# Two-layer modulated trunk with convolution, recurrence, attention and feed-forward branches

A Trainium2 kernel in Tile, and a series of changes to it. Each change is traced through the code, then its result is given.

Each layer runs a gated convolution, a gated recurrence over four heads, attention in two head pairs and a grouped feed-forward part. Matmul weights come by DMA into `rawt` or, for the first `modulation` calls, into `stage`, and `split_cols` turns them into a high and a low part, on the scalar and the vector engine, in one of the `NW = 3` slots of `wR`; inside `four_slots` the first split goes to two `ao` regions, so that four weight pairs can be held at once. `gemm` multiplies such a pair by split activations with three matmuls per contraction tile into one PSUM bank, once for each of the two column ranges in `HALF`. Generators interleave independent work: `weave` runs one core step and one `fill` step in turn, and `spread` inserts steps of `modulation`. Accesses to the same bytes are kept in the order in which the code writes them, while slot rotation and arena regions decide which bytes each step uses.

## The inputs

The reference program's inputs, by name, type and shape:

~~~text
x_prompt: float32 [1, 128, 1024]
x_sample: float32 [1, 512, 1024]
cache_k: float32 [1, 2, 128, 4, 2, 64]
cache_v: float32 [1, 2, 128, 4, 128]
state_hgrn: float32 [1, 2, 2, 4, 128, 128]
c: float32 [1, 1024]
c_ctx: float32 [1024]
w_mod: float32 [2, 1024, 6144]
b_mod: float32 [2, 6144]
norm1: float32 [2, 1024]
norm2: float32 [2, 1024]
w_in: float32 [2, 1024, 8192]
conv_w: float32 [2, 31, 512]
conv_b: float32 [2, 512]
conv_ln_g: float32 [2, 512]
conv_ln_b: float32 [2, 512]
hgrn_lb: float32 [2, 2, 512]
hgrn_norm: float32 [2, 128]
q_norm: float32 [2, 64]
k_norm: float32 [2, 64]
lambda_qk: float32 [2, 4, 64]
subln: float32 [2, 128]
w_branch: float32 [2, 1536, 1024]
w_out: float32 [2, 1024, 1024]
w_ffn_in: float32 [2, 1024, 5632]
w_ffn_out: float32 [2, 2816, 1024]
~~~

## The kernel

This version passes the check below. Parts that the changes do not touch are left out, as marked.

~~~python
import itertools
import math
from contextlib import ExitStack, contextmanager
from functools import partial
import concourse.bass as bass
import concourse.tile as tile
from concourse import mybir
from concourse._compat import with_exitstack
F32 = mybir.dt.float32
F32R = mybir.dt.float32r
I32 = mybir.dt.int32
U8 = mybir.dt.uint8
AF = mybir.ActivationFunctionType
ALU = mybir.AluOpType
AX = mybir.AxisListType
P = 128
NT = 640
KD = 8
DEPTH = 2
HALF = (slice(0, 256), slice(256, 640))
FF_GROUPS = (4, 2, 4, 4, 4, 4)
TAPS_PREP, TAPS_TILE = (10, 10, 8), 4
RAW = 2048
WSL = 1024
PK_BMOD, PK_N1, PK_N2, PK_CW, PK_CB, PK_LG, PK_LB, PK_HN, PK_SL = 0, 48, 56, 64, 188, 192, 196, 200, 201
PK_LAYER = 202
PK_HLB = DEPTH * PK_LAYER
PK_C = PK_HLB + 16
PK_COLS = PK_C + 16
RW_Q, RW_K, RW_L, RW_COLS = 0, 64, 128, 384
class Arena:
    G = 16
    def __init__(self, ap, cols):
        self.put(ap, cols)
    def put(self, ap, cols):
        assert not any(getattr(self, "busy", ()))
        self.ap, self.n, self.unit = ap, cols // self.G, NT // self.G
        self.freed = [0] * self.n
        self.busy = [False] * self.n
        self.clock = 0
    def alloc(self, cols, at=None):
        need = -(-cols // self.G)
        best = None
        run = 0
        for i in range(self.n):
            run = 0 if self.busy[i] else run + 1
            if run >= need and ((self.n - 1 - i) % self.unit == 0 or (at == 1 and need > self.unit)):
                s = i - need + 1
                t = max(self.freed[s : i + 1]) if at is None else at * s
                if best is None or t < best[0]:
                    best = (t, s)
        assert best is not None, ("arena full", cols, "".join("#" if b else "." for b in self.busy))
        s = best[1]
        for i in range(s, s + need):
            self.busy[i] = True
        return Region(self, s, need, self.ap[:, s * self.G : s * self.G + cols])
    def alloc2(self, cols):
        rs = [self.alloc(cols) for _ in range(2)]
        return sorted(rs, key=lambda r: r.s)
    def block(self, count, cols):
        r = self.alloc(count * cols, 1)
        n = cols // self.G
        return [Region(self, r.s + i * n, n, r.ap[:, i * cols : (i + 1) * cols]) for i in range(count)]
class Region:
    def __init__(self, arena, s, n, ap):
        self.arena, self.s, self.n, self.ap = arena, s, n, ap
    def free(self):
        a = self.arena
        a.clock += 1
        for i in range(self.s, self.s + self.n):
            assert a.busy[i]
            a.busy[i] = False
            a.freed[i] = a.clock
# ... lines 74 to 99 left out
):
    nc = tc.nc
    V, S, T, G = nc.vector, nc.scalar, nc.tensor, nc.gpsimd
    cpool = ctx.enter_context(tc.tile_pool(name="cpool", bufs=1))
    spool = ctx.enter_context(tc.tile_pool(name="spool", bufs=3))
    pspool = ctx.enter_context(tc.tile_pool(name="pspool", bufs=1, space=bass.MemoryType.PSUM))
    dpool = ctx.enter_context(tc.tile_pool(name="dpool", bufs=1, space=bass.MemoryType.DRAM))
    NW = 3
    wR = cpool.tile([P, NW, 2, WSL], F32R, name="wR")
    oR_cols = 14 * NT
    oR = cpool.tile([P, oR_cols], F32R, name="oR")
    cpad = cpool.tile([P, KD, 12], F32R, name="cpad")
    rawt = cpool.tile([P, 2, RAW], F32, name="rawt")
    ur = cpool.tile([P, 5, NT], F32, name="ur")
    ident = cpool.tile([P, P], F32, name="ident")
    ones = cpool.tile([P, P], F32, name="ones")
    junk = cpool.tile([P, P], F32, name="junk")
    masks = cpool.tile([P, 7, P], U8, name="masks")
    pk = cpool.tile([P, PK_COLS], F32, name="pk")
    modt = [cpool.tile([P, 48, 2], F32, name=f"modt{l}") for l in range(DEPTH)]
    modd = [cpool.tile([P, 4, KD, 2], F32, name=f"modd{l}") for l in range(DEPTH)]
    hlb = cpool.tile([P, DEPTH, 3, 8], F32, name="hlb")
    lps = [cpool.tile([P, 16], F32, name=f"lps{l}") for l in range(DEPTH)]
    AF_COLS, AX_COLS = 13280, KD * NT
    af = Arena(None, 0)
    ax = Arena(cpool.tile([P, AX_COLS], F32, name="aX"), AX_COLS)
    ao = Arena(oR, oR_cols)
    class Scope:
        def __init__(self, name, side):
            self.stack = ExitStack()
            self.name = name
            self.pool = self.stack.enter_context(tc.tile_pool(name=name, bufs=1, side=side, reuse_waits="tile"))
        def tile(self, shape, dt, name):
            return self.pool.tile(shape, dt, name=f"{name}_{self.name}")
        def close(self):
            self.stack.close()
    gd = [dpool.tile([P, KD, NT], F32, name=f"gd{i}") for i in range(2)]
    ga = [dpool.tile([P, KD, NT], F32, name=f"ga{i}") for i in range(2)]
    gg = [dpool.tile([P, 4, NT], F32, name=f"gg{i}") for i in range(2)]
    xd = dpool.tile([P, KD, NT], F32, name="xd")
    psum = pspool.tile([P, 8, 512], F32, name="psum")
    class Ring:
        def __init__(self):
            self.sets = []
            self.i = 0
        def use(self, sets):
            self.sets = sets
        def next(self):
            self.i += 1
            return self.sets[self.i % len(self.sets)]
    gring, wring, tring, mring = Ring(), Ring(), Ring(), Ring()
    def banks(kind):
        pairs = lambda *bs: [psum[:, b : b + 2] for b in bs]
        singles = lambda *bs: [psum[:, b] for b in bs]
        if kind == "gemm":
            gring.use(singles(0, 1, 2, 3))
            wring.use(pairs(4, 6))
            tring.use(pairs(4, 6))
        elif kind == "attention":
            gring.use(singles(0, 1, 6, 7))
            tring.use(pairs(2))
        elif kind == "scores":
            gring.use(singles(0, 1))
            tring.use(pairs(2))
            wring.use(pairs(4, 6))
        elif kind == "recurrence":
            gring.use(singles(0, 1, 2))
            wring.use(pairs(4, 6))
            tring.use(pairs(6))
            mring.use(singles(3))
        else:
            gring.use(singles(0, 1, 2, 4, 5))
            wring.use(pairs(6))
            tring.use(pairs(6))
            mring.use(singles(3))
    ctr = {"raw": 0, "wr": 0, "u": 0, "t": 0}
    tc.cur_priority = 1000000
    @contextmanager
    def prio(offset):
        p = tc.cur_priority
        tc.cur_priority = p - offset
        yield
        tc.cur_priority = p + 1
    def hp():
        return prio(20000)
    def flat(pair):
        return pair.rearrange("p b n -> p (b n)")[:, :NT]
    def f32(ap):
        return ap.bitcast(F32)
    def small(n, dt=F32):
        return spool.tile([P, n], dt, tag=f"small{n}_{dt}", name="small", bufs=4 if n <= 8 else 2)
    def next_u():
        ctr["u"] += 1
        return ur[:, ctr["u"] % 3]
    def next_t():
        ctr["t"] += 1
        return ur[:, 3 + ctr["t"] % 2]
    def load_raw(src, n, at=None):
        if at is None:
            ctr["raw"] += 1
            at = rawt[:, ctr["raw"] % 2, :n]
        dst = at
        if len(src.shape) == 3:
            dst = at.rearrange("p (a b) -> p a b", a=src.shape[1])
        with hp():
            nc.sync.dma_start(dst, src)
        return at
    def split_cols(raw3):
        K, c = raw3.shape[1], raw3.shape[2]
        if wx:
            parts = [r.ap[:, : K * c] for r in wx.pop()]
        else:
            ctr["wr"] += 1
            parts = [wR[:, ctr["wr"] % NW, i, : K * c] for i in range(2)]
        hi, lo = [x.rearrange("p (k c) -> p k c", k=K) for x in parts]
        with hp():
            S.copy(hi, raw3)
            V.tensor_tensor(out=lo, in0=raw3, in1=f32(hi), op=ALU.subtract)
        return [(hi[:, k], lo[:, k]) for k in range(K)]
    wx = []
    @contextmanager
    def four_slots():
        rs = [ao.alloc(WSL) for _ in range(2)]
        wx.append(rs)
        yield
        for r in rs:
            r.free()
    def split_act(src, hi, lo):
        S.copy(hi, src)
        return V.tensor_tensor(out=lo, in0=src, in1=f32(hi), op=ALU.subtract)
    def sub(wk, c):
        return [(h[:, c * P : (c + 1) * P], l[:, c * P : (c + 1) * P]) for h, l in wk]
    def gemm(wk, ak, hf):
        sl = HALF[hf]
        ps = gring.next()[:, : sl.stop - sl.start]
        n = len(wk)
        for k in range(n):
            (wh, wl), (ah, al) = wk[k], ak[k]
            for q, (w, a) in enumerate(((wh, ah), (wh, al), (wl, ah))):
                T.matmul(ps, lhsT=w, rhs=a[:, sl], start=k == 0 and q == 0, stop=k == n - 1 and q == 2)
        return ps, sl
    def gemm_tm(wk, ak, i):
        ps = gring.next()[:, :256]
        n = len(wk)
        sl = slice(i * P, (i + 1) * P)
        for k in range(n):
            (wh, wl), (ah, al) = wk[k], ak[k]
            for q, (a, w) in enumerate(((ah, wh), (ah, wl), (al, wh))):
                T.matmul(ps, lhsT=a[:, sl], rhs=w, start=k == 0 and q == 0, stop=k == n - 1 and q == 2)
        return ps
    def panel8(src):
        raw = load_raw(src, RAW).rearrange("p (k c) -> p k c", k=KD)
        return [split_cols(raw[:, :, c * P : (c + 1) * P]) for c in range(2)]
    def panel_tm(src):
        raw = load_raw(src, RAW).rearrange("p (k c) -> p k c", k=KD)
        return split_cols(raw[:, 0:4]) + split_cols(raw[:, 4:8])
    def panel_wide(src, K):
        raw = load_raw(src, K * 512).rearrange("p (k c) -> p k c", k=K)
        out = []
        n = WSL // K
        for c in range(0, 512, n):
            wk = split_cols(raw[:, :, c : c + n])
            out += [sub(wk, i) for i in range(n // P)]
        return out
    def rsqrt(dst, var, n):
        ti, t, hx = [spool.tile([P, n], dt, tag=f"rs{i}_{n}", name="rs", bufs=2) for i, dt in enumerate((I32, F32, F32))]
        V.tensor_scalar(out=ti, in0=var.bitcast(I32), scalar1=1, scalar2=None, op0=ALU.logical_shift_right)
        V.tensor_scalar(out=dst.bitcast(I32), in0=ti, scalar1=-1, scalar2=0x5F3759DF, op0=ALU.mult, op1=ALU.add)
        V.tensor_scalar(out=hx, in0=var, scalar1=-0.5, scalar2=None, op0=ALU.mult)
        for _ in range(3):
            V.tensor_tensor(out=t, in0=dst, in1=dst, op=ALU.mult)
            V.tensor_tensor(out=t, in0=t, in1=hx, op=ALU.mult)
            V.scalar_tensor_tensor(out=dst, in0=t, scalar=1.5, in1=dst, op0=ALU.add, op1=ALU.mult)
# ... lines 273 to 287 left out
    def streams(sl):
        out = []
        if sl.start < P:
            out.append((0, slice(sl.start, P)))
        out.append((1, slice(max(sl.start, P), sl.stop)))
        return out
    with hp():
        nc.sync.dma_start(pk, params)
    V.memset(ones, 1.0)
# ... lines 297 to 305 left out
    def pkl(l, c0, n=1):
        return pk[:, l * PK_LAYER + c0 : l * PK_LAYER + c0 + n]
    def modulation(l, v, stage=None):
        bank = mring.next()
        ps = bank[:8]
        for i in range(2):
            for half in range(2):
                raw = load_raw(wmod[l, 2 * v + i, half], RAW, None if stage is None else stage[2 * i + half])
                for q in range(2):
                    wk = split_cols(raw.rearrange("p (k c) -> p k c", c=512)[:, 2 * q : 2 * q + 2])
                    for kk in range(2):
                        k = half * 4 + q * 2 + kk
                        for j, w in enumerate(wk[kk]):
                            T.matmul(ps, lhsT=cpad[:, k, 4 - 4 * i : 12 - 4 * i], rhs=w, start=i == 0 and k == 0 and j == 0, stop=i == 1 and k == 7 and j == 1)
                yield
        ev = next_t()
        S.copy(ev[:8, :512], ps)
        for b in range(4):
            T.transpose(bank[:, b * 8 : (b + 1) * 8], ev[:8, b * P : (b + 1) * P], ident[:8, :8])
        mt = small(32)
        V.tensor_copy(mt, bank[:, :32])
# ... lines 327 to 330 left out
    def mod_finish(l, v, j=0, n=8):
        c = 8 * v + j
        dst = modt[l][:, c : c + n, :]
        bm = pkl(l, PK_BMOD + c, n)
        V.tensor_tensor(out=dst, in0=dst, in1=bm.unsqueeze(2).to_broadcast([P, n, 2]), op=ALU.add)
        if v in (1, 4):
            nm = pkl(l, (PK_N1 if v == 1 else PK_N2) + j, n)
            V.scalar_tensor_tensor(out=modd[l][:, 0 if v == 1 else 2, j : j + n], in0=dst, scalar=1.0, in1=nm.unsqueeze(2).to_broadcast([P, n, 2]), op0=ALU.add, op1=ALU.mult)
        if v in (2, 5):
            V.tensor_scalar(out=modd[l][:, 1 if v == 2 else 3, j : j + n], in0=dst, scalar1=0.5, scalar2=None, op0=ALU.mult)
    def mod_vectors(*regs):
        out, *cb = [r.ap for r in regs[:3]]
        stage = [r.ap for r in regs[3:]]
        for s in range(2):
# ... lines 345 to 347 left out
            V.tensor_scalar(out=cb[s], in0=cb[s], scalar1=0.5, scalar2=None, op0=ALU.mult)
        for i, (l, v) in enumerate([(0, 5)] + [(1, v) for v in range(6)]):
            for j in range(0, 8, 2):
                w = load_raw(wmodT[i, j // 2], RAW, stage[j // 2 % 2])
                for q in range(2):
                    if q:
                        yield
                    for s in range(2):
                        V.tensor_tensor_reduce(
                            out=out, in0=w[:, q * 1024 : (q + 1) * 1024], in1=cb[s], scale=1.0, scalar=0.0,
                            op0=ALU.mult, op1=ALU.add, accum_out=modt[l][:, 8 * v + j + q, s : s + 1])
                mod_finish(l, v, j, 2)
                yield
        for r in regs:
            r.free()
    def drain(gen):
        for _ in gen:
            pass
    def weave(core, fill, late=iter(())):
        for x in core:
            take(fill, 1)
            if x == "end":
                for _ in fill:
                    take(late, 2)
                drain(late)
    def spread(fill, other, lead=0):
        for n, _ in enumerate(fill, -lead):
            yield
            if n >= 0 and n % 4 == 3:
                take(other, 1)
    def take(gen, n):
        for _ in range(n):
            next(gen, None)
    h_act = []
    def open_h(name):
        sc = Scope(name, "left")
        hR = sc.tile([P, 2, KD, NT], F32R, "hR")
        h_act[:] = [(hR[:, 0, k, :], hR[:, 1, k, :]) for k in range(KD)]
        return sc
    def open_arena(name, side, cols):
        sc = Scope(name, side)
        af.put(sc.tile([P, cols], F32, "aF"), cols)
        return sc
    class SqSum:
        def __init__(self, ring, s):
            self.s = s
            self.n = [0, 0]
            self.ring = ring
        def add(self, src, hf):
            sl = HALF[hf]
            n = sl.stop - sl.start
            if self.n[hf] == 0:
                S.activation(self.s[:, sl], src[:, sl], AF.Square)
            else:
                sq = self.ring()
                S.activation(sq[:, :n], src[:, sl], AF.Square)
                V.tensor_tensor(out=self.s[:, sl], in0=self.s[:, sl], in1=sq[:, :n], op=ALU.add)
            self.n[hf] += 1
    def make_h(xs, sq, l, which, hf):
        sc = modd[l][:, 0 if which == 0 else 2]
        sh = modt[l][:, 0:8] if which == 0 else modt[l][:, 24:32]
        sl = HALF[hf]
        with hp():
            pb = stat_rstd(sq.s, sl, 1.0 / 1024, 1e-6)
        for j in range(KD):
            t = next_t()[:, : sl.stop - sl.start]
            hi, lo = h_act[j]
            for s, ss in streams(sl):
                tt = t[:, ss.start - sl.start : ss.stop - sl.start]
                pp = pb[:, ss.start - sl.start : ss.stop - sl.start]
                V.scalar_tensor_tensor(out=tt, in0=xs[j][:, ss], scalar=sc[:, j, s : s + 1], in1=pp, op0=ALU.mult, op1=ALU.mult)
                S.activation(hi[:, ss], tt, AF.Identity, bias=sh[:, j, s : s + 1])
                last = V.scalar_tensor_tensor(out=lo[:, ss], in0=tt, scalar=sh[:, j, s : s + 1], in1=f32(hi[:, ss]), op0=ALU.add, op1=ALU.subtract)
        return last
    def layer_params(l):
# ... lines 423 to 429 left out
        V.tensor_reduce(out=sm, in_=l4[:, :, 0], axis=AX.X, op=ALU.add)
        lq.free()
        S.activation(sm, sm, AF.Exp)
        V.tensor_tensor(out=lp[:, 0:1], in0=sm[:, 1:2], in1=sm[:, 0:1], op=ALU.subtract)
# ... lines 434 to 438 left out
    def rope_tables(l):
# ... lines 440 to 448 left out
        for w in range(2):
            ge = gains[:, w * 64 : (w + 1) * 64].rearrange("p (d t) -> p d t", t=2)
            C = rope[:, w, 0].rearrange("p i (d t) -> p i d t", t=2)
            Sn = rope[:, w, 1].rearrange("p i (d t) -> p i d t", t=2)
            for t in range(2):
# ... lines 454 to 458 left out
                else:
                    V.tensor_tensor(out=Sn[:, :, :, t], in0=sinT, in1=gb2, op=ALU.mult)
        tmp.free()
        return reg, rope, gains
    def lower_bounds():
# ... lines 464 to 475 left out
        for l in range(DEPTH):
            lb = small(8)
            if l == 0:
                V.tensor_tensor(out=lb, in0=e[:, 0:8], in1=e[:, 0:8], op=ALU.subtract)
            else:
                V.tensor_tensor(out=lb, in0=e[:, 0:8], in1=e[:, 8:16], op=ALU.add)
                V.tensor_tensor(out=lb, in0=lb, in1=e[:, 0:8], op=ALU.subtract)
            V.tensor_scalar(out=hlb[:, l, 0], in0=lb, scalar1=-0.5, scalar2=0.5, op0=ALU.mult, op1=ALU.add)
            V.tensor_tensor(out=hlb[:, l, 1], in0=hlb[:, l, 0], in1=lb, op=ALU.add)
            V.tensor_scalar(out=hlb[:, l, 2], in0=hlb[:, l, 0], scalar1=-1.0, scalar2=None, op0=ALU.mult)
    def ev_tanh(dst):
        def f(ps, sl):
            with hp():
                S.activation(dst[:, sl], ps, AF.Tanh, scale=0.5)
        return f
    def ev_silu2(dst):
        def f(ps, sl):
            with hp():
                S.activation(dst[:, sl], ps, AF.Tanh, scale=0.5)
                V.scalar_tensor_tensor(out=dst[:, sl], in0=dst[:, sl], scalar=1.0, in1=ps, op0=ALU.add, op1=ALU.mult)
        return f
    def tiles_g(jobs, lead=False):
        i = 0
        if lead:
            with four_slots():
                loaded = [(load(), evs) for load, evs in jobs[:2]]
                for hf in range(2):
                    for tiles, evs in loaded:
                        for wk, (ev, ak) in zip(tiles, evs):
                            ev(*gemm(wk, ak, hf))
                            yield
            i = 2
        for load, evs in jobs[i:]:
            for wk, (ev, ak) in zip(load(), evs):
                for hf in range(2):
                    ev(*gemm(wk, ak, hf))
                    yield
    def run_tiles(jobs, lead=False):
        drain(tiles_g(jobs, lead))
    def pan8(src):
        return lambda: panel8(src)
    CW = 688
    CO = 655
    def conv_gemm(l, lead):
        reg = af.alloc(5 * CW, 1)
        pads = [reg.ap[:, (j + 1) * CW : (j + 1) * CW + 685] for j in range(4)]
        accs = [reg.ap[:, j * CW : j * CW + CO] for j in range(4)]
        for j in range(4):
            for a, b in ((0, 15), (143, 158), (670, 685)):
                G.memset(pads[j][:, a:b], 0.0)
        ts = [next_u() for _ in range(2)]
        def ev_glu(j):
            t = ts[j % 2]
            def f(ps, sl):
                with hp():
                    for s, ss in streams(sl):
                        o = ss.start + (15 if s == 0 else 30)
                        V.scalar_tensor_tensor(
                            out=pads[j][:, o : o + ss.stop - ss.start], in0=t[:, ss], scalar=1.0,
                            in1=ps[:, ss.start - sl.start : ss.stop - sl.start], op0=ALU.add, op1=ALU.mult)
            return f
        jobs = []
        for q in range(2):
            jobs.append((pan8(win[l, 2 * q]), [(ev_tanh(ts[0]), h_act), (ev_tanh(ts[1]), h_act)]))
            jobs.append((pan8(win[l, 2 * q + 1]), [(ev_glu(2 * q), h_act), (ev_glu(2 * q + 1), h_act)]))
        run_tiles(jobs, lead)
        return reg, pads, accs
    def conv_taps(l, pads, accs):
        def w(j, t):
            return pkl(l, PK_CW + j * 31 + t)
        for j in range(4):
            V.tensor_scalar(out=accs[j], in0=pads[j][:, 0:CO], scalar1=w(j, 0), scalar2=lps[l][:, 4 + j : 5 + j], op0=ALU.mult, op1=ALU.add)
            for t in range(1, 31):
                V.scalar_tensor_tensor(out=accs[j], in0=pads[j][:, t : t + CO], scalar=w(j, t), in1=accs[j], op0=ALU.mult, op1=ALU.add)
                yield
    def behind(ins, gen, n):
        with tc.issue_after(ins.ins):
            take(gen, n)
    def conv_norm(l, reg, accs):
# ... lines 555 to 580 left out
    def conv_swish(l, reg, accs, out):
        for j in range(4):
# ... lines 583 to 586 left out
            V.scalar_tensor_tensor(out=u, in0=u, scalar=1.0, in1=xc, op0=ALU.add, op1=ALU.mult)
            hi = ao.alloc(NT)
            lo = ao.alloc(NT)
            split_act(u, hi.ap, lo.ap)
            out.append((hi, lo))
            if j == 3:
                reg.free()
            yield
    def hgrn_v(l, out):
        for pn in range(2):
            wk = panel_tm(win[l, 4 + pn])
            pr = af.alloc2(NT)
            out += pr
            for i in range(5):
                ps = gemm_tm(wk, h_act, i)
                with hp():
                    S.copy(both(pr)[:, :, i * P : (i + 1) * P], ps.rearrange("p (h c) -> p h c", h=2))
                yield
    def hgrn_gemm(l, hb, h):
        hb["q", h] = af.alloc(NT)
        hb["t", h] = af.alloc2(NT)
        u = next_u()
        tb, tf = [r.ap for r in hb["t", h]]
        yield from tiles_g([
            (pan8(win[l, 6 + 2 * h]), [(ev_silu2(hb["q", h].ap), h_act), (ev_tanh(tf), h_act)]),
            (pan8(win[l, 7 + 2 * h]), [(ev_silu2(u), h_act), (ev_tanh(tb), h_act)]),
        ])
        nc.sync.dma_start(gg[l][:, h, :], u)
    def both(rs, B=None):
        a = rs[0].ap
        (ps, pn), (_, n) = a.ap
        d = rs[1].ap.offset - a.offset
        if B is None:
            dims = [(d, 2), (1, n)]
        else:
            dims = [(2 * B, n // (2 * B)), (d + B, 2), (1, B)]
        return bass.AP(a.tensor, a.offset, [(ps, pn), *dims])
    def hgrn_core(l, h, vs, hb, bo):
# ... lines 625 to 640 left out
        A = af.alloc(NT)
# ... lines 642 to 649 left out
        def mix(lev):
            B = 1 << lev
            kc = kcs[lev % 2].ap
            S.copy(kc.rearrange("p (n b e) -> p n b e", b=2, e=B), both(gk, B))
            return kc
        kc = mix(0)
        for lev in range(7):
            B = 1 << lev
# ... lines 658 to 673 left out
            if lev == 6:
                o = spool.tile([P, 10], F32, tag="tend", name="tend", bufs=2).rearrange("p (d n) -> p d n", d=2)
# ... lines 676 to 741 left out
    def token_norm(ot, scale, eps):
        ss = small(5)
        for c in range(5):
            S.activation(junk, ot[:, c * P : (c + 1) * P], AF.Square, accum_out=ss[:, c : c + 1])
        var = small(5)
        V.tensor_scalar(out=var, in0=ss, scalar1=scale, scalar2=eps, op0=ALU.mult, op1=ALU.add)
        r = small(5)
        rsqrt(r, var, 5)
        o3 = ot.rearrange("p (c e) -> p c e", e=P)
        V.tensor_tensor(out=o3, in0=o3, in1=r.unsqueeze(2).to_broadcast([P, 5, P]), op=ALU.mult)
    def attn_views(reg):
        q3 = reg.ap[:, : 2 * NT].rearrange("p (h t) -> p h t", h=2)
        k3 = reg.ap[:, 2 * NT : 2 * NT + 1536].rearrange("p (h t) -> p h t", h=2)
        v3 = reg.ap[:, 2 * NT + 1536 :].rearrange("p (i c) -> p i c", i=6)
        return q3, k3, v3
    def attn_qk(l, p, w, tabs):
# ... lines 758 to 780 left out
        for i in range(4):
            C = rope[:, w, 0, i].unsqueeze(1).to_broadcast([P, 4, 64])
# ... lines 783 to 797 left out
    def attn_tr(l, p, w, reg, prep):
        sq, s3, _ = prep
        W = NT if w == 0 else 768
# ... lines 801 to 810 left out
    def attn_v(l, p, reg):
        wk = panel_tm(win[l, 16 + 3 * p])
        v3 = attn_views(reg)[2]
        nc.sync.dma_start(v3[:, 0], cv[l, :, 256 * p : 256 * (p + 1)])
        for i in range(5):
            ps = gemm_tm(wk, h_act, i)
            with hp():
                S.copy(v3[:, i if i else 5], ps)
        nc.sync.dma_start(ncv[l, :, 256 * p : 256 * (p + 1)], v3[:, 5])
    def split_keys(regs, parts, g):
        k = attn_views(regs[g // 2])[1][:, g % 2, :NT]
        ks = parts[:, g % 2 * 2 * NT : (g % 2 + 1) * 2 * NT].rearrange("p (c t) -> p c t", c=2)
        for c in range(2):
            own, other = (slice(64 * x, 64 * (x + 1)) for x in (c, 1 - c))
            S.copy(ks[own, c], k[own])
            V.tensor_tensor(out=ks[other, c], in0=k[own], in1=f32(ks[own, c]), op=ALU.subtract)
        return ks
    def split_queries(q, dst):
        for c in range(2):
            own, other = (slice(64 * x, 64 * (x + 1)) for x in (c, 1 - c))
            S.copy(dst[own, c], q[own])
            S.copy(dst[other, c], q[own])
            V.tensor_tensor(out=dst[own, 2 + c], in0=q[own], in1=f32(dst[own, c]), op=ALU.subtract)
        return dst
    def query_parts(parts, n):
        return parts[:, 4 * NT + n % 2 * 512 : 4 * NT + (n % 2 + 1) * 512].rearrange("p (c t) -> p c t", c=4)
    def attn_core(l, p, regs, parts, keys, out, taps, ends):
        q3, k3, v3 = attn_views(regs[p])
        work = ax.alloc(5 * NT)
# ... lines 840 to 869 left out
        def weigh(es, sm, nk):
            rc = small(2)
            V.reciprocal(rc, sm)
            rho = small(1)
            V.scalar_tensor_tensor(out=rho, in0=sm[:, 0:1], scalar=rc[:, 1:2], in1=lps[l][:, 0:1], op0=ALU.mult, op1=ALU.mult)
            V.scalar_tensor_tensor(out=es[0], in0=es[1], scalar=rho, in1=es[0], op0=ALU.mult, op1=ALU.add)
            return rc
        def turn(es, nk):
            ps = tring.next()
            for b in range(nk // P):
                T.transpose(ps[:, b // 4, (b % 4) * P : (b % 4 + 1) * P], es[0][:, b * P : (b + 1) * P], ident)
            S.copy(wbuf[:, :nk], flat(ps)[:, :nk])
            return ps
        def values(ps, hh, i, rc, nk):
            po = ps[:, 1, P : 2 * P]
            nb = nk // P
            for b in range(nb):
                T.matmul(po, lhsT=wbuf[:, b * P : (b + 1) * P], rhs=v3[:, b if i else 5, hh * P : (hh + 1) * P], start=b == 0, stop=b == nb - 1)
            if len(ots) == hh:
                ots.append(ax.alloc(NT))
            S.activation(ots[hh].ap[:, i * P : (i + 1) * P], po, AF.Copy, scale=rc[:, 0:1])
        def head_end(ot):
            ps = tring.next()
            for c in range(5):
                T.transpose(ps[:, c // 4, (c % 4) * P : (c % 4 + 1) * P], ot.ap[:, c * P : (c + 1) * P], ident)
            ot.free()
            hi = ao.alloc(NT)
            lo = ao.alloc(NT)
            S.activation(hi.ap, flat(ps), AF.Copy, scale=lps[l][:, 2:3])
            V.scalar_tensor_tensor(out=lo.ap, in0=flat(ps), scalar=lps[l][:, 2:3], in1=f32(hi.ap), op0=ALU.mult, op1=ALU.subtract)
            out.append((hi, lo))
        items = [(hh, i) for hh in range(2) for i in range(5)]
        qs = {}
        pend = None
        for n, it in enumerate(items + [None]):
            if pend is not None:
                (hh, i), (es, sm, nk) = pend
                rc = weigh(es, sm, nk)
            sc = scores(n, *it) if it is not None else None
            if n + 1 < len(items) and items[n + 1][1]:
                hh, i = items[n + 1]
                qs[n + 1] = split_queries(q3[:, hh, (i - 1) * P : i * P], query_parts(parts, n))
            if n % 5 == 2 and 2 * p + n // 5 < 3:
                g = 2 * p + n // 5 + 1
                keys[g] = split_keys(regs, parts, g)
            yield
            if pend is not None:
                hh, i = pend[0]
                if ends and i == 0:
                    ends.pop()()
                ps = turn(es, nk)
                yield
                values(ps, hh, i, rc, nk)
                if i == 4:
                    token_norm(ots[hh].ap, 1.0 / 128, 1e-6)
                    ends.append(partial(head_end, ots[hh]))
            pend = (it, sc)
        work.free()
        regs[p].free()
    def acts(lst):
        return [(hi.ap, lo.ap) for hi, lo in lst]
    def free_all(lst):
        for hi, lo in lst:
            hi.free()
            lo.free()
    def done(f):
        f()
        yield
    def released(lst):
        free_all(lst)
        yield
    def branch_out(l, b, j):
        raw = load_raw(wbr[l, b, j // 2], 1024).rearrange("p (k c) -> p k c", k=4)
        wk = split_cols(raw)
        return [sub(wk, 0), sub(wk, 1)]
    def gates_out(l, b, js, dst):
        for j in js[::2]:
            us = [next_u() for _ in range(2)]
            n = 0
            for _ in tiles_g([(pan8(win[l, 20 + 4 * b + j // 2]), [(ev_tanh(u), h_act) for u in us])]):
                n += 1
                if n % 2 == 0:
                    nc.sync.dma_start(dst[:, j + n // 2 - 1, :], us[n // 2 - 1])
                yield
    def branch_g(l, b, ms, src, js, first=False, fin=None, gates=None):
        def ev(u):
            def f(ps, sl):
                with hp():
                    V.scalar_tensor_tensor(out=u[:, sl], in0=u[:, sl], scalar=1.0, in1=ps, op0=ALU.add, op1=ALU.mult)
            return f
        for j in js[::2]:
# ... lines 961 to 965 left out
            if gates is not None:
                for q in range(2):
                    with hp():
                        nc.sync.dma_start(us[q], gates[:, j + q, :])
            else:
                yield from tiles_g([(pan8(win[l, 20 + 4 * b + j // 2]), [(ev_tanh(u), h_act) for u in us])])
            yield from tiles_g([(lambda: branch_out(l, b, j), [(ev(u), acts(src)) for u in us])])
            for q in range(2):
                if not first:
                    V.tensor_tensor(out=ms[j + q].ap, in0=ms[j + q].ap, in1=us[q], op=ALU.add)
                if fin is not None:
                    fin(j + q)
    def branch(*args, **kw):
        drain(branch_g(*args, **kw))
    def residual(ps, x, g, sl):
        with hp():
            for s, ss in streams(sl):
                last = V.scalar_tensor_tensor(out=x[:, ss], in0=ps[:, ss.start - sl.start : ss.stop - sl.start], scalar=g[:, s : s + 1], in1=x[:, ss], op0=ALU.mult, op1=ALU.add)
        return last
    def accumulate(load, ak, xs, g, other=iter(()), every=4):
        for pn in range(2):
            for j, wk in enumerate(load(pn), 4 * pn):
                for hf in range(2):
                    ps, sl = gemm(wk, ak, hf)
                    last = residual(ps, xs[j], g[:, j], sl)
                if j % every == every - 1:
                    behind(last, other, 1)
    def accumulate_last(load, ak, xs, g, after):
        with four_slots():
            tiles = load(0) + load(1)
            for hf in range(2):
                for j, wk in enumerate(tiles):
                    ps, sl = gemm(wk, ak, hf)
                    residual(ps, xs[j], g[:, j], sl)
                    after(j, hf)
                after(None, hf)
    banks("start")
    left = open_h("a0")
    right = open_arena("b0", "right", AF_COLS)
    stage = af.alloc(4 * RAW, -1)
    xr = [ax.alloc(NT, 1) for _ in range(KD)]
    with hp():
        nc.sync.dma_start(ident, ident_d)
    stages = [stage.ap[:, i * RAW : (i + 1) * RAW] for i in range(4)]
    drain(modulation(0, 1, stages))
    ssq = af.alloc(NT)
    sq = SqSum(next_u, ssq.ap)
    for j in range(KD):
        with hp():
            nc.sync.dma_start(xr[j].ap, xT[:, j, :])
        for hf in range(2):
            sq.add(xr[j].ap, hf)
    drain(modulation(0, 0, stages))
    for hf in range(2):
        make_h([r.ap for r in xr], sq, 0, 0, hf)
    ssq.free()
    for r in [stage] + xr:
        r.free()
    mk_ = af.alloc(7 * P)
    nc.sync.dma_start(mk_.ap, masks_d)
    V.tensor_copy(masks, mk_.ap.rearrange("p (b t) -> p b t", b=7))
    mk_.free()
    lower_bounds()
    for l in range(DEPTH):
        layer_params(l)
    for l in range(DEPTH):
        banks("gemm")
        creg, pads, accs = conv_gemm(l, True)
        taps = conv_taps(l, pads, accs)
# ... lines 1035 to 1052 left out
        prep = attn_qk(l, 1, 1, tabs)
        tabs[0].free()
        take(gates, 4)
        banks("scores")
        attn_tr(l, 1, 1, regs[1], prep)
        parts = ao.alloc(6 * NT, -1)
        for n in range(2):
            for c in range(2):
                G.memset(f32(query_parts(parts.ap, n)[64 * (1 - c) : 64 * (2 - c), 2 + c]), 0.0)
        ends = []
        keys = {0: split_keys(regs, parts.ap, 0)}
        weave(attn_core(l, 0, regs, parts.ap, keys, co, taps, ends), gates)
        vs = []
        hb = {}
        fill = itertools.chain(gates, hgrn_v(l, vs), hgrn_gemm(l, hb, 0))
        weave(attn_core(l, 1, regs, parts.ap, keys, co, taps, ends), fill)
        parts.free()
        drain(fill)
        drain(taps)
        banks("recurrence")
        bo = []
        ms = []
        aa = []
        mod = itertools.chain(*[modulation(0, v) for v in (2, 3, 4)]) if l == 0 else iter(())
        late = conv_norm(l, creg, accs)
        swish = conv_swish(l, creg, accs, aa)
        branch_c = lambda a, b: branch_g(l, 2, ms, co, range(a, b), True)
        branch_a = lambda a, b, gates=None: branch_g(l, 0, ms, aa, range(a, b), gates=gates)
        for h in range(4):
            if h == 0:
                rest = hgrn_gemm(l, hb, 1)
                fill = itertools.chain(itertools.islice(rest, 2), done(ends.pop()), rest, branch_c(0, 4))
            elif h == 1:
                late = itertools.islice(swish, 2)
                fill = itertools.chain(hgrn_gemm(l, hb, 2), branch_c(4, 8))
            elif h == 2:
                fill = itertools.chain(hgrn_gemm(l, hb, 3), branch_a(0, 4, ga[l]))
            else:
                fill = branch_a(4, 8)
            if h == 3:
                fill = itertools.chain(spread(fill, mod), mod, released(aa))
            elif h == 1:
                fill = itertools.chain(spread(fill, mod), released(co), swish)
            else:
                fill = spread(fill, mod, h == 0)
            weave(hgrn_core(l, h, vs, hb, bo), fill, late)
        banks("gemm")
        right.close()
        left.close()
        right = Scope(f"x{l}", "right")
        xt = right.tile([P, KD, NT], F32, "xt")
        xr = [xt[:, j] for j in range(KD)]
        left = open_h(f"f{l}")
        for j in range(KD):
            nc.sync.dma_start(xr[j], (xT if l == 0 else xd)[:, j, :])
        G1 = modd[l][:, 1]
        mh = {}
        def fin(j):
            hi = ao.alloc(NT)
            lo = ao.alloc(NT)
            split_act(ms[j].ap, hi.ap, lo.ap)
            ms[j].free()
            mh[j] = (hi, lo)
        def out_panel(k, n):
            return lambda pn: panel_wide(wout[l, :, k : k + n, 512 * pn : 512 * (pn + 1)], n)
        branch(l, 1, ms, bo, range(0, 2), fin=fin, gates=gd[l])
        branch(l, 1, ms, bo, range(2, 4), gates=gd[l])
        accumulate(out_panel(0, 2), acts([mh[0], mh[1]]), xr, G1)
        free_all([mh[0], mh[1]])
# ... lines 1122 to 1133 left out
        sq = SqSum(next_u, ssq.ap)
        def after(j, hf):
            if j is not None:
                with hp():
                    sq.add(xr[j], hf)
            else:
                make_h(xr, sq, l, 1, hf)
        accumulate_last(out_panel(4, 4), acts([mh[j] for j in range(4, 8)]), xr, G1, after)
        free_all([mh[j] for j in range(4, 8)])
        ssq.free()
        mods = iter(())
        if l + 1 < DEPTH:
# ... lines 1146 to 1150 left out
        def after2(j, hf):
            if l + 1 < DEPTH:
                if j is not None:
                    with hp():
                        sq.add(xr[j], hf)
                    nc.sync.dma_start(xd[:, j, HALF[hf]], xr[j][:, HALF[hf]])
                else:
                    make_h(xr, sq, l + 1, 0, hf)
            elif j is not None:
                nc.sync.dma_start(y[:, j, HALF[hf]], xr[j][:, HALF[hf]])
        for gi, gn in enumerate(FF_GROUPS):
            ffs = []
            jobs = []
            ends = []
            for _ in range(gn):
                hi = ao.alloc(NT)
                lo = ao.alloc(NT)
                def evs(hi=hi, lo=lo):
                    t = next_u()
                    def up(ps, sl):
                        with hp():
                            V.tensor_tensor(out=t[:, sl], in0=t[:, sl], in1=ps, op=ALU.mult)
                        ends.append(split_act(t[:, sl], hi.ap[:, sl], lo.ap[:, sl]))
                    return [(ev_silu2(t), h_act), (up, h_act)]
                jobs.append((pan8(wfi[l, f]), evs()))
                ffs.append((hi, lo))
                f += 1
            if gi == 0:
                run_tiles(jobs[:2], True)
                jobs = jobs[2:]
            for job in jobs:
                for n, _ in enumerate(tiles_g([job])):
                    if n > 1:
                        behind(ends[-1], mods, 1)
            f0 = (f - gn) // 2
            load = lambda pn: panel_wide(wfo[l, pn, :, f0 : f0 + gn // 2], gn)
            if gi < len(FF_GROUPS) - 1:
                accumulate(load, acts(ffs), xr, modd[l][:, 3], mods, 1 if gi == 0 else 4)
            else:
                drain(mods)
                if l + 1 < DEPTH:
                    mid.close()
                    left.close()
                    left = open_h(f"a{l + 1}")
                accumulate_last(load, acts(ffs), xr, modd[l][:, 3], after2)
            free_all(ffs)
        ssq.free()
        right.close()
        if l + 1 < DEPTH:
# ... lines 1200 to 1255 left out
_INS = ["xT", "wmod", "wmodT", "crow", "win", "wbr", "wout", "wfi", "wfo", "params", "rows", "ckT", "cv", "shg", "ident_d", "masks_d", "cos_d", "sin_d"]
_OUTS = [("y", (128, 8, 640)), ("nck", (2, 128, 512)), ("ncv", (2, 128, 512)), ("nst", (2, 2, 4, 128, 128))]
def kernel(**inputs):
# ... lines 1259 to 1266 left out
    for name in _INS:
        a = lay[name]
        arrays[f"in_{name}_dram"] = a
        args.append(nc.dram_tensor(f"in_{name}_dram", a.shape, _mybir.dt.from_np(a.dtype), kind="ExternalInput").ap())
    for i, (_, shape) in enumerate(_OUTS):
        args.append(nc.dram_tensor(f"out_{i}_dram", shape, _mybir.dt.float32, kind="ExternalOutput").ap())
# ... lines 1273 to 1285 left out
~~~

## The check

Each version is built for the chip and then run in the instruction-level simulator with its race detector on. The run must end, and the outputs must be finite and agree with the reference within bounds. A version can fail by a data race (a PSUM bank conflict among them), a semaphore race, a deadlock, NaN or inf, wrong values, a read of memory that it has not written, or a refusal by the build. The simulator fills memory that was never written with NaN and refuses most reads of bytes that still belong to an earlier tile. Tile gives a tile its slot at its first write; tiles of one tag take their slots in the order in which the code first writes them, while other ready work may be reordered; a deadlock over slots is found when the kernel is built.

## Change 1, to the kernel above

~~~diff
--- before.py
+++ after.py
@@ -206,24 +206,13 @@
         return at
     def split_cols(raw3):
         K, c = raw3.shape[1], raw3.shape[2]
-        if wx:
-            parts = [r.ap[:, : K * c] for r in wx.pop()]
-        else:
-            ctr["wr"] += 1
-            parts = [wR[:, ctr["wr"] % NW, i, : K * c] for i in range(2)]
-        hi, lo = [x.rearrange("p (k c) -> p k c", k=K) for x in parts]
+        ctr["wr"] += 1
+        hi = wR[:, ctr["wr"] % NW, 0, : K * c].rearrange("p (k c) -> p k c", k=K)
+        lo = wR[:, ctr["wr"] % NW, 1, : K * c].rearrange("p (k c) -> p k c", k=K)
         with hp():
             S.copy(hi, raw3)
             V.tensor_tensor(out=lo, in0=raw3, in1=f32(hi), op=ALU.subtract)
         return [(hi[:, k], lo[:, k]) for k in range(K)]
-    wx = []
-    @contextmanager
-    def four_slots():
-        rs = [ao.alloc(WSL) for _ in range(2)]
-        wx.append(rs)
-        yield
-        for r in rs:
-            r.free()
     def split_act(src, hi, lo):
         S.copy(hi, src)
         return V.tensor_tensor(out=lo, in0=src, in1=f32(hi), op=ALU.subtract)
@@ -370,10 +359,10 @@
                 for _ in fill:
                     take(late, 2)
                 drain(late)
-    def spread(fill, other, lead=0):
-        for n, _ in enumerate(fill, -lead):
+    def spread(fill, other):
+        for n, _ in enumerate(fill):
             yield
-            if n >= 0 and n % 4 == 3:
+            if n % 3 == 2:
                 take(other, 1)
     def take(gen, n):
         for _ in range(n):
@@ -497,13 +486,12 @@
     def tiles_g(jobs, lead=False):
         i = 0
         if lead:
-            with four_slots():
-                loaded = [(load(), evs) for load, evs in jobs[:2]]
-                for hf in range(2):
-                    for tiles, evs in loaded:
-                        for wk, (ev, ak) in zip(tiles, evs):
-                            ev(*gemm(wk, ak, hf))
-                            yield
+            loaded = [(load(), evs) for load, evs in jobs[:2]]
+            for hf in range(2):
+                for tiles, evs in loaded:
+                    for wk, (ev, ak) in zip(tiles, evs):
+                        ev(*gemm(wk, ak, hf))
+                        yield
             i = 2
         for load, evs in jobs[i:]:
             for wk, (ev, ak) in zip(load(), evs):
@@ -991,14 +979,13 @@
                 if j % every == every - 1:
                     behind(last, other, 1)
     def accumulate_last(load, ak, xs, g, after):
-        with four_slots():
-            tiles = load(0) + load(1)
-            for hf in range(2):
-                for j, wk in enumerate(tiles):
-                    ps, sl = gemm(wk, ak, hf)
-                    residual(ps, xs[j], g[:, j], sl)
-                    after(j, hf)
-                after(None, hf)
+        tiles = load(0) + load(1)
+        for hf in range(2):
+            for j, wk in enumerate(tiles):
+                ps, sl = gemm(wk, ak, hf)
+                residual(ps, xs[j], g[:, j], sl)
+                after(j, hf)
+            after(None, hf)
     banks("start")
     left = open_h("a0")
     right = open_arena("b0", "right", AF_COLS)
@@ -1094,7 +1081,7 @@
             elif h == 1:
                 fill = itertools.chain(spread(fill, mod), released(co), swish)
             else:
-                fill = spread(fill, mod, h == 0)
+                fill = spread(fill, mod)
             weave(hgrn_core(l, h, vs, hb, bo), fill, late)
         banks("gemm")
         right.close()
~~~

The change removes `four_slots` and `wx`, so every `split_cols` call takes its pair from `wR`, and `spread` now draws from `other` after every third step of `fill`, without a lead. Two things are to be checked: whether each `wR` slot filled ahead of the loops in `tiles_g` and `accumulate_last` stays unwritten until its last matmul, and whether each `modulation` step leaves the `wR` slots of unfinished `gemm` tiles alone.

With `NW = 3`, every `split_cols` call now takes slot `ctr["wr"] % NW`. In `conv_gemm(l, True)`, the line `loaded = [(load(), evs) for load, evs in jobs[:2]]` runs two `panel8` calls of two splits each before any matmul. They take slots s+1, s+2, s+3 and s+4, and s+4 is s+1 modulo 3. The second tile of `win[l, 1]` replaces the first tile of `win[l, 0]`, so both `hf` passes for `ts[0]` use foreign weights. `load(0) + load(1)` also makes four splits at K = 4.

For head 0 of layer 0, two steps of `rest`, one of `done` and two more of `rest` are steps 0 to 4 of `fill`. Step 5 splits two tiles into slots a and a+1 and multiplies the first for `hf` 0. `n % 3 == 2` holds at 5, so a `modulation` step fills a+2 and a+3, which is a again, and step 6 reads it.

That is a fault of a second kind. The convolution stands earlier in the code, so it goes wrong first. Code order is kept throughout, so nothing races and the values are wrong.

Verdict: it gives wrong values.

Result: the version gave wrong values.

~~~text
output 0 (1, 128, 1024): relative error 7.810e-01 (under 2e-2 is asked for); farthest at (0, 40, 95): -9.906230926513672 for 8.386341094970703
output 1 (1, 512, 1024): relative error 7.820e-01 (under 2e-2 is asked for); farthest at (0, 310, 194): 9.788400650024414 for -17.066789627075195
output 2 (1, 2, 128, 4, 2, 64): relative error 4.116e-01 (under 2e-2 is asked for); farthest at (0, 1, 67, 1, 1, 0): 1.063550591468811 for -1.844049334526062
output 3 (1, 2, 128, 4, 128): relative error 4.062e-01 (under 2e-2 is asked for); farthest at (0, 1, 2, 0, 97): 2.2371666431427 for -0.7125535011291504
output 4 (1, 2, 2, 4, 128, 128): relative error 3.268e-01 (under 2e-2 is asked for); farthest at (0, 1, 0, 2, 126, 83): -0.12513653934001923 for -1.9686485528945923
~~~

## Change 2, to the kernel above

~~~diff
--- before.py
+++ after.py
@@ -1094,7 +1094,7 @@
             elif h == 1:
                 fill = itertools.chain(spread(fill, mod), released(co), swish)
             else:
-                fill = spread(fill, mod, h == 0)
+                fill = spread(fill, mod)
             weave(hgrn_core(l, h, vs, hb, bo), fill, late)
         banks("gemm")
         right.close()
~~~

The change drops the lead argument for the first head, so `spread` draws its `modulation` steps from `mod` one step of `fill` earlier there. Two things are to be checked: whether the two `split_cols` calls of each `modulation` step avoid every `wR` slot that a pending `gemm` still reads, and whether all of `mod` is drawn before `modt` and `modd` of that layer are read.

For head 0, `fill` has two steps of `rest`, one of `done`, six more of `rest`, then jobs of four steps from `branch_c(0, 4)`. A `panel8` job puts its tiles in slots c-1 and c and reads each in two steps. The jobs occupy steps 0, 1, 3, 4, then 5 to 8, 9 to 12, 13 to 16 and so on. `n % 4 == 3` now draws after steps 3, 7, 11, 15, 19 and 23, each the third step of a job. The first tile has had both `hf` passes, and only slot c is pending. The two splits of a `modulation` step take c+1 and c+2, which modulo 3 are not c. A `branch_out` job holds both tiles in one slot, its newest, so the same arithmetic spares it.

Of the 25 steps, six are followed by a draw; with the lead, steps 4, 8, up to 24 were also six. Heads 1 to 3 thus meet the same remainder of `mod`. At head 3, `itertools.chain(spread(fill, mod), mod, released(aa))` holds all that is left, and `weave` empties it in `for _ in fill:`. `accumulate` with `G1` and `make_h(xr, sq, l, 1, hf)` stand after that loop.

Verdict: it passes the check.

Result: the version passed the check.

## Change 3, on top of change 2

~~~diff
--- before.py
+++ after.py
@@ -206,24 +206,13 @@
         return at
     def split_cols(raw3):
         K, c = raw3.shape[1], raw3.shape[2]
-        if wx:
-            parts = [r.ap[:, : K * c] for r in wx.pop()]
-        else:
-            ctr["wr"] += 1
-            parts = [wR[:, ctr["wr"] % NW, i, : K * c] for i in range(2)]
-        hi, lo = [x.rearrange("p (k c) -> p k c", k=K) for x in parts]
+        ctr["wr"] += 1
+        hi = wR[:, ctr["wr"] % NW, 0, : K * c].rearrange("p (k c) -> p k c", k=K)
+        lo = wR[:, ctr["wr"] % NW, 1, : K * c].rearrange("p (k c) -> p k c", k=K)
         with hp():
             S.copy(hi, raw3)
             V.tensor_tensor(out=lo, in0=raw3, in1=f32(hi), op=ALU.subtract)
         return [(hi[:, k], lo[:, k]) for k in range(K)]
-    wx = []
-    @contextmanager
-    def four_slots():
-        rs = [ao.alloc(WSL) for _ in range(2)]
-        wx.append(rs)
-        yield
-        for r in rs:
-            r.free()
     def split_act(src, hi, lo):
         S.copy(hi, src)
         return V.tensor_tensor(out=lo, in0=src, in1=f32(hi), op=ALU.subtract)
@@ -497,13 +486,12 @@
     def tiles_g(jobs, lead=False):
         i = 0
         if lead:
-            with four_slots():
-                loaded = [(load(), evs) for load, evs in jobs[:2]]
-                for hf in range(2):
-                    for tiles, evs in loaded:
-                        for wk, (ev, ak) in zip(tiles, evs):
-                            ev(*gemm(wk, ak, hf))
-                            yield
+            loaded = [(load(), evs) for load, evs in jobs[:2]]
+            for hf in range(2):
+                for tiles, evs in loaded:
+                    for wk, (ev, ak) in zip(tiles, evs):
+                        ev(*gemm(wk, ak, hf))
+                        yield
             i = 2
         for load, evs in jobs[i:]:
             for wk, (ev, ak) in zip(load(), evs):
@@ -991,14 +979,13 @@
                 if j % every == every - 1:
                     behind(last, other, 1)
     def accumulate_last(load, ak, xs, g, after):
-        with four_slots():
-            tiles = load(0) + load(1)
-            for hf in range(2):
-                for j, wk in enumerate(tiles):
-                    ps, sl = gemm(wk, ak, hf)
-                    residual(ps, xs[j], g[:, j], sl)
-                    after(j, hf)
-                after(None, hf)
+        tiles = load(0) + load(1)
+        for hf in range(2):
+            for j, wk in enumerate(tiles):
+                ps, sl = gemm(wk, ak, hf)
+                residual(ps, xs[j], g[:, j], sl)
+                after(j, hf)
+            after(None, hf)
     banks("start")
     left = open_h("a0")
     right = open_arena("b0", "right", AF_COLS)
~~~

The change deletes `four_slots` and `wx`, so the weight splits in the lead part of `tiles_g` and in `accumulate_last` use only the rotating `wR` slots. Two things are to be checked: whether all weight pairs in `loaded` are intact in `wR` until the second `hf` pass of `tiles_g` ends, and whether all pairs in `tiles` are intact until the second `hf` pass of `accumulate_last` ends.

`wR` has `NW = 3` slots, and each `split_cols` call advances `ctr["wr"]` by one. The first lead call is `conv_gemm(l, True)` in layer 0. Its `loaded` list runs `panel8(win[l, 0])` and `panel8(win[l, 1])`, two splits each, before the first `gemm`. The four calls write slots s+1, s+2, s+3 and s+4, and s+4 equals s+1 modulo 3. The pair meant for `ev_tanh(ts[0])` is replaced by the second tile of `win[l, 1]`. Both `hf` passes then compute `ts[0]` from the wrong weights, and `ev_glu(0)` multiplies that into `pads[0]`.

In `accumulate_last`, `panel_wide` with K = 4 has `n = WSL // K`, which is 256, so 512 columns take two splits per panel. `load(0) + load(1)` makes four splits, and the last one lands on the slot of `tiles[0]` and `tiles[1]`. This second fault is met later, after the heads of the layer.

Writes and reads of one slot stay in code order: first split, fourth split, matmul. Nothing races and everything is written, but the products are wrong.

Verdict: it gives wrong values.

Result: the version gave wrong values.

~~~text
output 0 (1, 128, 1024): relative error 7.810e-01 (under 2e-2 is asked for); farthest at (0, 40, 95): -9.906230926513672 for 8.386341094970703
output 1 (1, 512, 1024): relative error 7.327e-01 (under 2e-2 is asked for); farthest at (0, 243, 993): -8.348164558410645 for 15.333950996398926
output 2 (1, 2, 128, 4, 2, 64): relative error 4.116e-01 (under 2e-2 is asked for); farthest at (0, 1, 67, 1, 1, 0): 1.063550591468811 for -1.844049334526062
output 3 (1, 2, 128, 4, 128): relative error 4.062e-01 (under 2e-2 is asked for); farthest at (0, 1, 2, 0, 97): 2.2371666431427 for -0.7125535011291504
output 4 (1, 2, 2, 4, 128, 128): relative error 3.268e-01 (under 2e-2 is asked for); farthest at (0, 1, 0, 2, 126, 83): -0.12513653934001923 for -1.9686485528945923
~~~

## Change 4, to the kernel above

~~~diff
--- before.py
+++ after.py
@@ -991,14 +991,13 @@
                 if j % every == every - 1:
                     behind(last, other, 1)
     def accumulate_last(load, ak, xs, g, after):
-        with four_slots():
-            tiles = load(0) + load(1)
-            for hf in range(2):
-                for j, wk in enumerate(tiles):
-                    ps, sl = gemm(wk, ak, hf)
-                    residual(ps, xs[j], g[:, j], sl)
-                    after(j, hf)
-                after(None, hf)
+        tiles = load(0) + load(1)
+        for hf in range(2):
+            for j, wk in enumerate(tiles):
+                ps, sl = gemm(wk, ak, hf)
+                residual(ps, xs[j], g[:, j], sl)
+                after(j, hf)
+            after(None, hf)
     banks("start")
     left = open_h("a0")
     right = open_arena("b0", "right", AF_COLS)
~~~

The change takes the `four_slots` context out of `accumulate_last`, whose weight splits then all go to `wR`, and leaves it in `tiles_g`. Two things are to be checked: whether `load(0) + load(1)` fills no `wR` slot twice before both `hf` passes have read it, and whether each pair that `four_slots` still puts in `wx` is popped by a `split_cols` call of the lead part of `tiles_g`.

The first call is `accumulate_last(out_panel(4, 4), ...)` in layer 0. `panel_wide` gets K = 4, so `n = WSL // K` is 256, and the loop over 512 columns calls `split_cols` twice per panel. Each call yields two entries through `sub`. `tiles = load(0) + load(1)` therefore makes four calls for eight entries, all before `for hf in range(2):`. With `wx` empty, the calls take slots s+1, s+2, s+3 and s+4 of `wR`, and with `NW = 3` the last is s+1 again.

`tiles[0]` and `tiles[1]` then point at the bytes of `tiles[6]` and `tiles[7]`. Code order on the slot puts the fourth split before every matmul, so in both passes `residual` adds to `xs[0]` and `xs[1]` products of the weights meant for `xs[6]` and `xs[7]`. No access is unordered; the residual stream is simply wrong.

In `tiles_g`, `four_slots` appends one list to `wx`, and the next statement builds `loaded`. Its first `split_cols` pops that list, and the other three calls use three different `wR` slots. This place holds and does not help the first.

Verdict: it gives wrong values.

Result: the version gave wrong values.

~~~text
output 0 (1, 128, 1024): relative error 7.498e-01 (under 2e-2 is asked for); farthest at (0, 48, 206): 8.913446426391602 for -12.192992210388184
output 1 (1, 512, 1024): relative error 6.881e-01 (under 2e-2 is asked for); farthest at (0, 283, 7): -21.100202560424805 for 1.7309019565582275
output 2 (1, 2, 128, 4, 2, 64): relative error 3.915e-01 (under 2e-2 is asked for); farthest at (0, 1, 103, 2, 0, 31): 1.7338017225265503 for -0.9071824550628662
output 3 (1, 2, 128, 4, 128): relative error 3.858e-01 (under 2e-2 is asked for); farthest at (0, 1, 15, 1, 26): 0.570257842540741 for -2.3266255855560303
output 4 (1, 2, 2, 4, 128, 128): relative error 3.141e-01 (under 2e-2 is asked for); farthest at (0, 1, 0, 2, 126, 83): -0.24293193221092224 for -1.9686485528945923
~~~

## Change 5, to the kernel above

~~~diff
--- before.py
+++ after.py
@@ -497,13 +497,12 @@
     def tiles_g(jobs, lead=False):
         i = 0
         if lead:
-            with four_slots():
-                loaded = [(load(), evs) for load, evs in jobs[:2]]
-                for hf in range(2):
-                    for tiles, evs in loaded:
-                        for wk, (ev, ak) in zip(tiles, evs):
-                            ev(*gemm(wk, ak, hf))
-                            yield
+            loaded = [(load(), evs) for load, evs in jobs[:2]]
+            for hf in range(2):
+                for tiles, evs in loaded:
+                    for wk, (ev, ak) in zip(tiles, evs):
+                        ev(*gemm(wk, ak, hf))
+                        yield
             i = 2
         for load, evs in jobs[i:]:
             for wk, (ev, ak) in zip(load(), evs):
~~~

The change takes the `four_slots` context out of the lead part of `tiles_g`, whose weight splits then all go to `wR`, and leaves it in `accumulate_last`. Two things are to be checked: whether the `ao` regions that `accumulate_last` still gets through `wx` overlap no live activation, and whether every weight pair in `loaded` keeps its `wR` slot until its `gemm` for the second `hf` has read it.

`accumulate_last` still enters `four_slots`, which calls `ao.alloc(WSL)` twice. `alloc` sets `run` back to 0 at every unit whose `busy` flag is set, so a region covers only free units, and it marks them busy until `r.free()` after the `yield`. The activations that it reads from `mh` or `ffs` are freed by `free_all` only after `accumulate_last` returns, so their units are still busy and cannot be chosen. The pair is popped by the first of the four splits, and the other three fill the three `wR` slots once each. This place holds.

The lead part of `tiles_g` builds `loaded` from two jobs. Each `panel8` splits twice, so four calls run before the first `gemm`, with `wx` empty. They take slots s+1, s+2, s+3 and s+4 of `wR`; with `NW = 3`, s+4 is s+1. In `conv_gemm` the second tile of `win[l, 1]` overwrites the first tile of `win[l, 0]`. Code order places that write before the matmuls, so both `hf` passes feed `ev_tanh(ts[0])` with wrong weights, and `ev_glu(0)` carries them into `pads[0]`.

Verdict: it gives wrong values.

Result: the version gave wrong values.

~~~text
output 0 (1, 128, 1024): relative error 3.447e-01 (under 2e-2 is asked for); farthest at (0, 13, 95): -1.55098557472229 for -10.993261337280273
output 1 (1, 512, 1024): relative error 3.555e-01 (under 2e-2 is asked for); farthest at (0, 310, 167): -1.7710647583007812 for 11.339698791503906
output 2 (1, 2, 128, 4, 2, 64): relative error 1.519e-01 (under 2e-2 is asked for); farthest at (0, 1, 3, 0, 0, 0): 0.11104217916727066 for -0.9412263035774231
output 3 (1, 2, 128, 4, 128): relative error 1.508e-01 (under 2e-2 is asked for); farthest at (0, 1, 74, 3, 33): 2.8968236446380615 for 1.83926260471344
output 4 (1, 2, 2, 4, 128, 128): relative error 1.151e-01 (under 2e-2 is asked for); farthest at (0, 1, 1, 1, 7, 19): -1.0397663116455078 for -0.5013864040374756
~~~
